# A change to a kernel

A Trainium2 kernel in raw Bass. Each change is traced through the code before it is run; then its result is given, and at the end why.

## The inputs

From the reference program:

~~~python
D_MODEL = 1024
BATCH = 1
SEQ = 512
DEPTH = 1
N_HEADS = 8
QK_NOPE_DIM = 64
QK_ROPE_DIM = 32
V_HEAD_DIM = 64
Q_LORA_RANK = 256
KV_LORA_RANK = 128
ATTN_WIDTH = N_HEADS * V_HEAD_DIM
CONV_WIDTH = 512
CONV_K = 3
N_BRANCH = 2
BRANCH_WIDTH = 512
D_FF = 2816
N_SUB = 3
ROPE_THETA = 10000.0
Q_BLOCK = 128
EPS = 1e-6
IN_COLS = Q_LORA_RANK + KV_LORA_RANK + QK_ROPE_DIM + 3 * CONV_WIDTH + N_BRANCH * D_MODEL
GRID_W = 64
CTX_LEN = 256
D_FOURIER = 256
FOURIER_GROUPS = 4
D_CONV = 256
CONV_WIDTH_2 = 31
N_NA_HEADS = 8
NA_HEAD_DIM = 64
D_NA = N_NA_HEADS * NA_HEAD_DIM
WIN_ROWS = 8
WIN_COLS = 16
QKV_START = D_FOURIER + 2 * D_CONV
KV_START = QKV_START + D_NA
D_IN = QKV_START + 3 * D_NA
D_MIX = D_FOURIER + D_CONV + D_NA
D_FF_2 = 4 * D_MODEL
N_MOD = 6
RMS_EPS = 1e-6
LN_EPS = 1e-5
_drawn_inputs = setup_inputs
def setup_inputs(seed=0):
    out = dict(first_inputs(seed))
    for name, value in second_inputs(seed + 1).items():
        if name != "x":
            out[name + "_2"] = value
    return out
def setup_inputs(seed=0):
    import zlib
    import numpy as np
    out = dict(_drawn_inputs(seed))
    spreads = {}
    factors = {'b_ada': 2.979,
     'q_a_norm': 8.0,
     'kv_a_norm': 8.0,
     'q_norm_nope': 8.0,
     'k_norm_nope': 8.0,
     'q_norm_rope': 8.0,
     'k_norm_rope': 8.0,
     'norm1_g_2': 4.511,
     'conv_dw_b_2': 30.781,
     'conv_norm_g_2': 20.909,
     'conv_norm_b_2': 49.707,
     'conv_pw_b_2': 44.007,
     'na_rpb_2': 8.0,
     'norm2_g_2': 3.664}
    for name, (base, spread) in spreads.items():
        noise = np.random.default_rng([zlib.crc32(name.encode()), seed]).standard_normal(out[name].shape)
        drawn = base * np.exp(spread * noise) if base else spread * noise
        out[name] = __import__('jax').numpy.asarray(drawn.astype(out[name].dtype))
    for name, factor in factors.items():
        out[name] = (out[name] * factor).astype(out[name].dtype)
    return out
~~~

## The kernel

This version passes the check below. Parts that the changes do not touch are left out, as marked.

~~~python
import numpy as np
import concourse.bass as bass
from concourse import mybir
from contextlib import ExitStack, contextmanager
F32 = mybir.dt.float32
F32R = mybir.dt.float32r
I32 = mybir.dt.int32
ALU = mybir.AluOpType
ACT = mybir.ActivationFunctionType
AX = mybir.AxisListType
P = 128
D = 1024
KC = D // P
S = 512
TT = S // P
CTX = 256
FF = 2816
EPS, LN_EPS = 1e-6, 1e-5
H = 8
DN, DR, DV = 64, 32, 64
DQ = DN + DR
QR, KR = 256, 128
CW, CK = 512, 3
COLS, ROWS = 64, 8
WIN = 16
QC = 16
KW = 32
NEAR = (0, QC // 2, QC // 2 + WIN, 2 * WIN)
VARIANT = (0, 1, 1, 2)
RPB_R, RPB_C = 2 * ROWS - 1, 2 * WIN - 1
SPAN = (ROWS - 1) * RPB_C + KW + WIN
BIAS_BANKS = (2, 3, 5)
SPAN_IN = SPAN - SPAN % 16
CW2, CK2 = 256, 31
PAD2 = CK2 // 2
DH = 64
# ... lines 37 to 40 left out
RING = 4
LEAD = 3
STRIP = KC * P
GEM = 256
GEM_RING = 4
# ... lines 46 to 48 left out
U_FFN0 = 0
U_LATENT = U_FFN0 + FFN_STRIPS
U_CONV = U_LATENT + 4
U_GATE = U_CONV + 12
U_BRANCH = U_GATE + 16
U_OUT = U_BRANCH + KC
# ... lines 55 to 57 left out
U_OUT2 = U_IN2 + 18
U_MLP = U_OUT2 + KC
MLP_PARTS = 4
STRIPS = U_MLP + MLP_PARTS * 2 * KC
V_NORM, V_N1G, V_N2G, V_FIN = 0, 24, 32, 40
V_QA, V_KVA, V_DWB, V_LNG, V_LNB, V_PWB, V_CONV, V_ROWS = 48, 50, 51, 53, 55, 57, 59, 71
C_1, C_2, C_CTX = 0, 8, 16
M_2, M_CTX, M_COLS = 72, 120, 136
A_1, A_2, A_CTX, A_COLS = 0, 24, 40, 48
class Tally:
    def __init__(self, sem):
        self.sem, self.n, self.it, self.per, self.start = sem, 0, None, 0, 0
    def enter(self, it, per):
        self.it, self.per, self.start = it, per, self.n
    def leave(self, times):
        assert self.n == self.start + self.per, (self.sem, self.n, self.start, self.per)
        self.n, self.it = self.start + self.per * times, None
    def add(self, k=1):
        self.n += k
        return self.n if self.it is None else self.it * self.per + self.n
@contextmanager
def loop(eng, times, *tallies):
    if times == 1:
        yield 0
        return
    with eng.Fori(0, times) as it:
        for t, per in tallies:
            t.enter(it, per)
        yield it
        for t, per in tallies:
            t.leave(times)
def block_pair_kernel(nc, a, out):
    with ExitStack() as ctx:
        place = [(nc.sbuf_base + 63) // 64 * 64]
        def sb(name, shape, dt=F32, over=None):
            size = int(np.prod(shape[1:])) * 4
            offset = place[0] if over is None else over
            if over is None:
                place[0] += (size + 63) // 64 * 64
            t = nc.alloc_sbuf_tensor_at(name, shape, dt, offset=offset)
            where[name] = offset
            return t
        where = {}
        X = sb("X", [P, KC * S])
        H_HI = sb("H_HI", [P, KC * S], F32R)
        H_LO = sb("H_LO", [P, KC * S], F32R)
        place[0] += 64
        COL3 = sb("COL3", [P, 2 * CK2])
        CSIL = sb("CSIL", [P, 3 * KC])
        RMS = sb("RMS", [P, 2 * TT])
        A_HI = sb("A_HI", [P, KC * S], F32R)
        A_LO = sb("A_LO", [P, KC * S], F32R)
        RAW = sb("RAW", [P, RING * STRIP])
# ... lines 111 to 117 stand in the diff
        FLIP = sb("FLIP", [P, P])
        SUM32 = sb("SUM32", [P, 32])
        MOD = sb("MOD", [P, M_COLS])
        AMOD = sb("AMOD", [P, A_COLS])
        GHALF = sb("GHALF", [P, 3 * KC])
        CONST = sb("CONST", [P, 4])
        STAT = sb("STAT", [P, 256])
        FOLDED = sb("FOLDED", [P, M_COLS * 4])
        SQ = sb("SQ", [P, 2 * S])
        UN = sb("UN", [P, 2 * S])
        NRM = sb("NRM", [P, 4 * S], over=where["SQ"])
# ... lines 129 to 131 left out
        HF = sb("HF", [P, 2 * S], over=where["UN"])
        SSUM = sb("SSUM", [P, S])
# ... lines 134 to 137 left out
        GBUF = sb("GBUF", [P, GEM_RING * KC * GEM], over=scratch)
        GACC = sb("GACC", [P, 2 * GEM], over=scratch + GEM_RING * KC * GEM * 4)
        PBUF = sb("PBUF", [P, 3 * KC * GEM], over=scratch + 35 * 1024)
        GTURN = sb("GTURN", [P, GEM], over=where["GACC"] + 2 * GEM * 4)
        GATES = sb("GATES", [P, 2 * KC * S], over=scratch)
        XV = sb("XV", [P, 4 * S], over=scratch)
# ... lines 144 to 150 left out
        def small_sb(name, shape, dt=F32):
# ... lines 152 to 156 left out
        FREQ = small_sb("FREQ", [P, DR // 2])
# ... lines 158 to 177 left out
        KEYS = S + CTX
# ... lines 179 to 182 left out
        VTC = sb("VTC", [P, 4 * CTX], over=scratch + 52 * 1024)
# ... lines 184 to 190 left out
        ACC = sb("ACC", [P, 2 * S], over=where["A_HI"] + 6 * S * 4)
# ... lines 192 to 197 left out
        BIAS = sb("BIAS", [P, 3 * H * ROWS * KW], over=where["H_HI"])
# ... lines 199 to 204 left out
        PROB2 = sb("PROB2", [P, 4 * S], over=where["SQ"])
        XTOK = sb("XTOK", [P, TT * D], over=where["A_HI"])
# ... lines 207 to 213 stand in the diff
        def sem(name):
            return ctx.enter_context(nc.semaphore(name))
        raw_in = [sem(f"raw_in{i}") for i in range(RING)]
        hi_ready = sem("hi_ready")
        lo_ready = sem("lo_ready")
# ... lines 219 to 229 stand in the diff
        cols_turned = sem("cols_turned")
        cols_ready = sem("cols_ready")
# ... lines 232 to 238 stand in the diff
        stat_ready = sem("stat_ready")
        std_ready = sem("std_ready")
        diag_ready = sem("diag_ready")
        rinv_ready = sem("rinv_ready")
        un_ready = sem("un_ready")
        nhi_ready = sem("nhi_ready")
        h_ready = sem("h_ready")
        silu_ready = sem("silu_ready")
        ahi_ready = sem("ahi_ready")
        alo_ready = sem("alo_ready")
        dve_seq = sem("dve_seq")
        pool_seq = sem("pool_seq")
# ... lines 251 to 320 left out
        def chunk(t, k, n=S):
            return t[:, bass.ds(k * n, n)]
# ... lines 323 to 335 left out
        def window_bank(n):
            b = bank[4 + n % 4][:, :]
# ... lines 338 to 343 stand in the diff
        w2 = [rows_of(a["ffn_w2"][0, f]) for f in range(2)]
        w_in, w_out = rows_of(a["w_in"][0]), rows_of(a["w_out"][0])
        w_branch = rows_of(a["w_branch"][0].rearrange("g k d -> (g k) d"))
        w_ada, ada_2 = rows_of(a["w_ada"][0]), rows_of(a["ada_w_2"][0])
# ... lines 348 to 362 left out
        T_ADA = 9 * D // GEM
        T_2 = T_ADA + 6 * D // GEM
# ... lines 365 to 370 stand in the diff
                dst = strip_of(RAW, slot)[:, 0:src.shape[1] * src.shape[2]]
                sp.wait_ge(lo_ready, u + 1)
                sp.dma_start(dst.rearrange("p (k n) -> p k n", k=src.shape[1]), src).then_inc(raw_in[slot], 16)
            def load_gem(slot, src):
                dst = GBUF[:, slot * KC * GEM:(slot + 1) * KC * GEM].rearrange("p (k n) -> p k n", k=KC)
                sp.dma_start(dst, src).then_inc(gem_in[slot], 16)
# ... lines 377 to 380 left out
            def load_gem_after(slot, seq, src):
                sp.wait_ge(gem_done, seq - (GEM_RING - 1))
                load_gem(slot, src)
            def load_ffn(u, f, seq, w13, w2, src):
                for part, (c0, chunks) in enumerate(FFN_PARTS):
                    ups, tile_up, downs, tile_down = GEM_PLAN[f][part]
                    per = up_turn(ups, chunks)
                    def turn(it, first=0):
                        for j in range(2 * per):
                            col = (it * per + (j // 2 + c0)) * P + (j % 2) * FF
                            if j >= first:
                                load_strip(it * 2 * per + (u + j), (u + j) % RING, w13[:, :, bass.ds(col, P)])
# ... lines 393 to 399 stand in the diff
                        with loop(sp, chunks // per) as it:
                            turn(it)
                    u, seq = u + 2 * chunks, seq + ups
                    for m in range(KC):
                        load_strip(u + m, (u + m) % RING, w2[:, c0:c0 + chunks, m * P:(m + 1) * P])
                        if downs and m in GEM_AFTER:
# ... lines 406 to 443 stand in the diff
            sp.dma_start(FREQ[:, :], a["rope_freq"]).then_inc(head_in, 16)
            sp.dma_start(CAUSAL[:, :], a["causal"]).then_inc(head_in, 16)
            flat = a["na_rpb_2"].rearrange("a h r c -> (a h r c)")
# ... lines 447 to 497 left out
            sp.wait_ge(out_done, 16 * TT)
        @block.gpsimd
        def _(pool):
            pool.memset(IDENT[:, :], 0.0).then_inc(pool_seq, 1)
            pool.memset(ONES[:, :], 1.0).then_inc(const_ready, 1)
# ... lines 503 to 539 stand in the diff
            def wait_strip(u):
                pe.wait_ge(lo_ready, u + (1 + RING))
                pe.wait_ge(bank_free, u + 1)
# ... lines 543 to 559 left out
            def strips(u0, count, hi, lo, chunks=KC, n=S, each=None):
                with loop(pe, count // RING) as it:
                    for j in range(RING):
                        strip(it * RING + (u0 + j), (u0 + j) % RING, hi, lo, chunks, n, each=each if j == 0 else None)
            def first_strips(u0, hi, lo, each):
# ... lines 565 to 567 left out
                for k in range(KC):
# ... lines 569 to 573 left out
                    pe.wait_ge(each[2], each[3] + k + 1)
                    for s, cut in zip(slots, at):
# ... lines 576 to 581 stand in the diff
                strips(u0 + RING, count - RING, hi, lo)
            sq, sq_last, diag = Tally(sq_used), Tally(sq_ready), Tally(diag_ready)
            h, nhi, alo = Tally(h_ready), Tally(nhi_ready), Tally(alo_ready)
            h.n = alo.n = 2
            pe.sem_inc(strip_done, RING)
            def keep_warm(count, b=7):
                for _ in range(count):
                    pe.matmul(bank[b][:, 0:P], IDENT[:, :], ONES[:, :], start=True, stop=True)
            def stat(b=4, warm=4):
                pe.wait_ge(sq_used, sq.add(KC - 1))
                for t in range(TT):
                    pe.matmul(bank[b][:, t:t + 1], SSUM[:, t * P:(t + 1) * P], ONES[:, 0:1], start=t == 0, stop=False)
                keep_warm(warm)
                pe.wait_ge(sq_ready, sq_last.add(KC))
                for t in range(TT):
                    mm = pe.matmul(bank[b][:, t:t + 1], SQ[:, S + t * P:S + (t + 1) * P], ONES[:, 0:1], start=False, stop=t == TT - 1)
                mm.then_inc(stat_ready, 1)
# ... lines 599 to 605 left out
            def fold(c0, c1, tiles):
                pe.wait_ge(gem_done, tiles)
                for r in range(4):
                    mm = pe.matmul(bank[5][32 * r:32 * r + 32, c0:c1], SUM32[:, :],
                                   FOLDED[:, 4 * c0 + r:4 * c1:4], start=True, stop=True)
                mm.then_inc(mod_summed, 1)
            def normed():
                return nhi_ready, nhi.add(KC) - KC, h_ready, h.add(KC) - KC
            def widened(chunks):
# ... lines 615 to 621 stand in the diff
                    u += 2 * chunks
                    after_up[i]()
# ... lines 624 to 865 left out
            def turn_back(half):
                for t in range(TT):
                    if t == TT - 1 and half:
                        pe.wait_ge(std_ready, 6)
                    for k in range(4 * half, 4 * half + 4):
                        if t == 0:
                            pe.wait_ge(y_ready, k + 1)
                        mm = pe.transpose(bank[4 - 4 * half + t][:, k % 4 * P:(k % 4 + 1) * P],
                                          YT[:, k * S + t * P:k * S + (t + 1) * P], IDENT[:, :])
# ... lines 875 to 911 stand in the diff
            stat()
            spread()
# ... lines 914 to 920 left out
        def _(act):
# ... lines 922 to 925 left out
            def split_next(u0, it, j):
                u = u0 + j + LEAD
                if not isinstance(it, int) or it * RING + u < STRIPS:
                    split_hi(it * RING + u, u % RING, it + u // RING)
            silu, ahi, un = Tally(silu_ready), Tally(ahi_ready), Tally(un_ready)
            std, nhi, hsum = Tally(stat_ready), Tally(nhi_ready), Tally(head_sum)
            def square(k, j):
                act.activation(SQ[:, j * S:(j + 1) * S], chunk(X, k), ACT.Square).then_inc(sq_ready, 1)
            def token_rms(b=4):
                act.wait_ge(stat_ready, std.add())
                act.activation(RMS[:, 0:TT], bank[b][:, 0:TT], ACT.Sqrt, bias=CONST[:, 0:1], scale=1.0 / D).then_inc(std_ready, 1)
            def norm(shift, between=None):
                for k in range(KC):
                    act.wait_ge(un_ready, un.add())
                    act.activation(chunk(H_HI, k), chunk(NRM, k % 4), ACT.Identity,
                                   bias=MOD[:, shift + k:shift + k + 1]).then_inc(nhi_ready, 1)
# ... lines 942 to 964 stand in the diff
                    for j in range(RING):
                        split_next(u0, it, j)
# ... lines 967 to 988 left out
            def mixer1():
# ... lines 990 to 1037 left out
                def values():
                    for n in range(2 * H, 2 * H + TT, 2):
                        act.wait_ge(turned, n + 1)
                        act.activation(chunk(V, n - 2 * H), bank[4 + n % 4][:, :], ACT.Copy).then_inc(turn_act, 1)
                attend(0, lambda p: (p % TT + 1) * P, PROB, PT,
                       lambda c, src: act.activation(chunk(A_HI, c), src, ACT.Copy), values)
                with loop(act, KC // RING) as it:
                    for j in range(RING):
# ... lines 1046 to 1052 stand in the diff
                    split_next(U_CTX, 0, s)
                    act.wait_ge(strip_done, U_CTX + s + 1 + RING)
                    dst = KT2[:, s * KEYS + S:(s + 1) * KEYS] if s < 4 else chunk(VTC, s - 4, CTX)
                    act.activation(dst, bank[(U_CTX + s) % RING][:, 0:CTX], ACT.Copy).then_inc(bank_free, 1)
# ... lines 1057 to 1107 left out
                def outputs():
                    for i, m in enumerate((2, 3, 0, 1)):
# ... lines 1110 to 1112 left out
                        else:
                            ins = act.activation(chunk(A_HI, m), bank[4 + i][:, :], ACT.Identity,
                                                 bias=COL1[:, V_PWB + m - 2:V_PWB + m - 1])
# ... lines 1116 to 1122 stand in the diff
                for part in range(MLP_PARTS):
                    u = U_MLP + 2 * KC * part
                    with loop(act, KC // RING) as it:
                        for j in range(RING):
                            split_next(u, it, j)
                            act.wait_ge(strip_done, it * RING + (u + j + 1 + RING))
                            act.activation(SG[:, j % 2 * S:(j % 2 + 1) * S], bank[(u + j) % RING][:, :],
                                           ACT.Relu).then_inc(silu_ready, 1)
# ... lines 1131 to 1163 stand in the diff
            norm(48)
            u = U_FFN1
            for i, (_, chunks) in enumerate(FFN_PARTS):
                ffn_up(u, chunks)
                u += 2 * chunks
                if i == 1:
                    act.wait_ge(ctx_in, 16)
                    for t in range(2):
                        act.activation(SQ[:, :], CTOK[:, t * D:(t + 1) * D], ACT.Square,
                                       accum_out=STAT[:, 200 + t:201 + t]).then_inc(ctx_sq, 1)
# ... lines 1174 to 1180 stand in the diff
                        act.wait_ge(ctx_full, k + 1)
                        act.activation(chunk(C_HI, k, CTX), chunk(HF, k % 4, CTX), ACT.Copy).then_inc(chi_ready, 1)
# ... lines 1183 to 1191 left out
        def _(dve):
            seq = Tally(dve_seq)
            def after(ins):
                ins.then_inc(dve_seq, 1)
                dve.wait_ge(dve_seq, seq.add())
            def split_lo(u, slot):
                dve.wait_ge(hi_ready, u + 1)
                dve.tensor_tensor(strip_of(W_LO, slot), strip_of(RAW, slot), strip_of(W_HI, slot).bitcast(F32),
                                  ALU.subtract).then_inc(lo_ready, 1)
            def split_next(u0, it, j, per=RING):
                u = u0 + j + LEAD
                if not isinstance(it, int) or it * per + u < STRIPS:
                    split_lo(it * per + u, u % RING)
            silu, ahi, nhi, std = Tally(silu_ready), Tally(ahi_ready), Tally(nhi_ready), Tally(std_ready)
            hsq, hstd, rinv = Tally(head_sq), Tally(head_std), Tally(rinv_ready)
# ... lines 1207 to 1213 stand in the diff
                for k in range(KC):
                    if k < 2:
# ... lines 1216 to 1228 left out
            def gem_step(slot, seq_no, vec, at, also=None):
                dve.wait_ge(gem_in[slot], gem_of[slot].add(16))
                if not isinstance(seq_no, int) or seq_no:
                    dve.wait_ge(gem_done, seq_no)
# ... lines 1233 to 1239 stand in the diff
                after(dve.tensor_tensor(MOD[:, c0:c1], bank[5][:, c0:c1], COL2[:, bias:bias + c1 - c0], ALU.add))
            def factors(dst, scale, weight):
                return dve.scalar_tensor_tensor(out=AMOD[:, dst:dst + KC], in0=MOD[:, scale:scale + KC], scalar=1.0,
                                                in1=COL1[:, weight:weight + KC], op0=ALU.add, op1=ALU.mult)
# ... lines 1244 to 1254 left out
                def normed(k):
                    if k >= 4:
                        dve.wait_ge(h_ready, start + k - 3)
                    dve.scalar_tensor_tensor(out=chunk(NRM, k % 4), in0=chunk(X, k), scalar=AMOD[:, factor + k:factor + k + 1],
                                             in1=bank[4][:, :], op0=ALU.mult, op1=ALU.mult).then_inc(un_ready, 1)
# ... lines 1260 to 1269 left out
                        between(k // 2)
            def ffn_up(u0, chunks, ups, seq_no, vec, tile, also):
# ... lines 1272 to 1281 stand in the diff
                        dve.wait_ge(strip_done, it * 2 * per + (g + 2 + RING))
                        dve.tensor_tensor(HF[:, p * S:(p + 1) * S], SG[:, p * S:(p + 1) * S], bank[(g + 1) % RING][:, :],
                                          ALU.mult).then_inc(bank_free, 2)
                        split_next(u0, it, 2 * c + 1, 2 * per)
                        dve.wait_ge(ahi_ready, ahi.add())
                        dve.tensor_tensor(chunk(A_LO, it * per + c), HF[:, p * S:(p + 1) * S],
# ... lines 1288 to 1293 stand in the diff
                        split_next(u0, it, j)
                        dve.wait_ge(strip_done, it * RING + (u0 + j + 1 + RING))
# ... lines 1296 to 1610 left out
            def context():
# ... lines 1612 to 1614 left out
                for k in range(KC + 1):
# ... lines 1616 to 1622 left out
                    if k >= 1:
                        dve.wait_ge(chi_ready, k)
                        dve.tensor_tensor(chunk(C_LO, k - 1, CTX), chunk(HF, (k - 1) % 4, CTX),
                                          chunk(C_HI, k - 1, CTX).bitcast(F32), ALU.subtract).then_inc(clo_ready, 1)
# ... lines 1627 to 1643 stand in the diff
            norm(A_1 + 2 * KC, 48)
            ffn(U_FFN1, 1, T_ADA, C_2, 2 * KC, C_CTX, [last_gate, context_rms, second_modulation], [nothing, context, nothing])
# ... lines 1646 to 1662 left out
    turn = 2 * np.pi * np.outer(feat, feat) / DH
    two = np.kron(np.eye(2), np.cos(turn)), np.kron(np.eye(2), np.sin(turn))
    tok = np.arange(S)
    turn = 2 * np.pi * (np.outer(tok, tok) % S) / S
    scale = 1.0 / np.sqrt(S * DH)
# ... lines 1668 to 1693 left out
~~~

## The check

Each version is built for the chip and then run in the instruction-level simulator with its race detector on. The run must end, and the outputs must be finite and agree with the reference within bounds. A version can fail by a data race, a semaphore race, a deadlock, NaN or inf, wrong values, a read of memory that it has not written, or a refusal by the build. The simulator fills memory that was never written with NaN and refuses most reads of bytes that still belong to an earlier tile.

## Change 1, to the kernel above

~~~diff
--- before.py
+++ after.py
@@ -111,7 +111,6 @@
         W_HI = sb("W_HI", [P, RING * STRIP], F32R)
         W_LO = sb("W_LO", [P, RING * STRIP], F32R)
         COL1 = sb("COL1", [P, V_ROWS + 1])
-        CRAW = sb("CRAW", [P, 3 * KC])
         COL2 = sb("COL2", [P, M_CTX])
         IDENT = sb("IDENT", [P, P])
         ONES = sb("ONES", [P, P])
@@ -207,7 +206,10 @@
         ROWS1 = sb("ROWS1", [V_ROWS, P], over=where["A_LO"])
         ROWS2 = sb("ROWS2", [M_CTX, P], over=where["A_LO"] + 512)
         ROWS3 = sb("ROWS3", [2 * CK2, P], over=where["A_LO"] + 1024)
-        GROW = sb("GROW", [1, 3 * GEM], over=where["A_LO"] + 2048)
+        CROW = sb("CROW", [3 * KC, P], over=where["A_LO"] + 1536)
+        GROW = sb("GROW", [P, 2 * GEM], over=where["A_LO"] + 2048)
+        CWIDE = sb("CWIDE", [P, KC * 32], over=where["A_LO"] + 4096)
+        PBUF3 = sb("PBUF3", [P, KC * GEM], over=where["A_LO"] + 8192)
         YT = sb("YT", [P, KC * S], over=where["H_HI"])
         YTOK = sb("YTOK", [P, TT * D], over=where["A_HI"])
         bank = [ctx.enter_context(nc.psum_tensor(f"bank{i}", [P, S], F32)) for i in range(8)]
@@ -219,11 +221,16 @@
         strip_done = sem("strip_done")
         bank_free = sem("bank_free")
         rows_in = sem("rows_in")
-        x_in = sem("x_in")
+        x_in = [sem(f"x_in{i}") for i in range(TT)]
         gem_in = [sem(f"gem_in{i}") for i in range(GEM_RING)]
         gem_done = sem("gem_done")
-        pe_gem_in = [sem(f"pe_gem_in{i}") for i in range(3)]
-        pe_gem_done = sem("pe_gem_done")
+        pe_gem_in = [sem(f"pe_gem_in{i}") for i in range(4)]
+        cwide_zero = sem("cwide_zero")
+        cond_turned = sem("cond_turned")
+        xsq_done = sem("xsq_done")
+        first_raw = [sem(f"first_raw{i}") for i in range(RING)]
+        first_hi = sem("first_hi")
+        first_lo = sem("first_lo")
         grow_ready = sem("grow_ready")
         ident_ready = sem("ident_ready")
         const_ready = sem("const_ready")
@@ -232,7 +239,8 @@
         cond_in = sem("cond_in")
         cond_ready = sem("cond_ready")
         x_turned = sem("x_turned")
-        x_ready = sem("x_ready")
+        x_act = sem("x_act")
+        x_dve = sem("x_dve")
         mod_summed = sem("mod_summed")
         sq_ready = sem("sq_ready")
         sq_used = sem("sq_used")
@@ -338,6 +346,19 @@
             return b if n >= 8 else b.rearrange("p (t f) -> p t f", t=4)
         def strip_of(t, slot):
             return t[:, slot * STRIP:(slot + 1) * STRIP]
+        X_ORDER = (6, 7, 4, 5, 0, 1, 2, 3)
+        X_ACT = (0, 4, 6)
+        def first_tile(k):
+            if k < GEM_RING:
+                return GBUF[:, k * KC * GEM:(k + 1) * KC * GEM]
+            if k < GEM_RING + 3:
+                return PBUF[:, (k - GEM_RING) * KC * GEM:(k - GEM_RING + 1) * KC * GEM]
+            return PBUF3[:, :]
+        first_in = gem_in + pe_gem_in
+        def first_half(t, slot, half):
+            return t[:, slot * STRIP + half * STRIP // 2:slot * STRIP + (half + 1) * STRIP // 2]
+        def shift_and_scale(t, k):
+            return t[:, 0:2 * KC].rearrange("p (s k) -> p s k", s=2)[:, :, k:k + 1]
         def rows_of(w):
             return w.rearrange("(k p) n -> p k n", p=P)
         w13 = [rows_of(a["ffn_w13"][0, f]) for f in range(2)]
@@ -365,6 +386,14 @@
         rpb = nc.dram_tensor("rpb_padded", (2 * WIN + H * RPB_R * RPB_C,), F32, kind="Internal").ap()
         IN2_COLS = [c * P for c in (0, 1, 4, 2, 5, 3)] + [c * P for c in range(6, 18)]
         block = ctx.enter_context(nc.Block())
+        def rows(eng, done, dst, names):
+            at = 0
+            for name in names:
+                v = a[name]
+                flat = v.rearrange(" ".join("abc"[:len(v.shape)]) + " -> (" + " ".join("abc"[:len(v.shape)]) + ")") if len(v.shape) > 1 else v
+                n = int(np.prod(v.shape)) // P
+                eng.dma_start(dst[at:at + n, :], flat.rearrange("(r p) -> r p", p=P)).then_inc(done, 16)
+                at += n
         @block.sync
         def _(sp):
             def load_strip(u, slot, src):
@@ -393,7 +422,7 @@
                             if ups and j % 2 and j // 2 < GEM_RING:
                                 load_gem_after(j // 2, it * GEM_RING + (seq + j // 2), src(tile_up(it, j // 2)))
                     if u == U_FFN0:
-                        turn(0, LEAD)
+                        turn(0, RING)
                         for it in range(1, chunks // per):
                             turn(it)
                     else:
@@ -406,38 +435,28 @@
                             g = GEM_AFTER.index(m)
                             load_gem_after(g, seq + g, src(tile_down(0, g)))
                     u, seq = u + KC, seq + downs
-            def rows(dst, names):
-                at = 0
-                for name in names:
-                    v = a[name]
-                    flat = v.rearrange(" ".join("abc"[:len(v.shape)]) + " -> (" + " ".join("abc"[:len(v.shape)]) + ")") if len(v.shape) > 1 else v
-                    n = int(np.prod(v.shape)) // P
-                    sp.dma_start(dst[at:at + n, :], flat.rearrange("(r p) -> r p", p=P)).then_inc(rows_in, 16)
-                    at += n
             def ada(t):
                 return w_ada[:, :, bass.ds(t * GEM, GEM)]
             def ada2(t):
                 return ada_2[:, :, bass.ds((t - T_ADA) * GEM, GEM)]
-            with nc.allow_non_contiguous_dma(reason="1024 numbers, 8 to a partition"):
-                for i, name in enumerate(("c", "c_2", "c_ctx_2")):
-                    v = a[name] if len(a[name].shape) > 1 else a[name].unsqueeze(0)
-                    sp.dma_start(CRAW[:, i * KC:(i + 1) * KC], v.rearrange("a (k p) -> p (a k)", p=P)).then_inc(cond_in, 16)
-            for t in range(GEM_RING):
-                load_gem(t, ada(t))
-                if t == 1:
-                    rows(ROWS1, ["norm_w", "norm1_g_2", "norm2_g_2", "final_norm_g_2", "q_a_norm", "kv_a_norm", "conv_dw_b_2",
-                                 "conv_norm_g_2", "conv_norm_b_2", "conv_pw_b_2", "conv_w"])
-                    rows(ROWS2, ["b_ada", "ada_b_2"])
-                    rows(ROWS3, ["conv_dw_w_2"])
-                    for i in range(TT):
-                        sp.dma_start(XTOK[:, i * D:(i + 1) * D], a["x"][0, i * P:(i + 1) * P, :]).then_inc(x_in, 16)
-                else:
-                    i = (0, None, 1, 2)[t]
-                    sp.dma_start(PBUF[:, i * KC * GEM:(i + 1) * KC * GEM].rearrange("p (k n) -> p k n", k=KC),
-                                 ada(5 + i)).then_inc(pe_gem_in[i], 16)
-            load_gem_after(0, GEM_RING, ada(GEM_RING))
-            for j in range(LEAD):
-                load_strip(U_FFN0 + j, j, w13[0][:, :, j // 2 * P + j % 2 * FF:j // 2 * P + j % 2 * FF + P])
+            def load_chunk(k):
+                tile = first_tile(k).rearrange("p (k s n) -> p k s n", k=KC, s=2)
+                for i in range(2):
+                    sp.dma_start(tile[:, :, i, :], w_ada[:, :, i * D + k * P:i * D + (k + 1) * P]).then_inc(first_in[k], 16)
+            def load_halves(half):
+                for j in range(RING):
+                    src = w13[0][:, half * KC // 2:(half + 1) * KC // 2, j // 2 * P + j % 2 * FF:j // 2 * P + j % 2 * FF + P]
+                    sp.dma_start(first_half(RAW, j, half).rearrange("p (k n) -> p k n", k=KC // 2),
+                                 src).then_inc((first_raw, raw_in)[half][j], 16)
+            for i in range(TT):
+                sp.dma_start(XTOK[:, i * D:(i + 1) * D], a["x"][0, i * P:(i + 1) * P, :]).then_inc(x_in[i], 16)
+            load_chunk(0)
+            load_halves(0)
+            for k in range(1, 4):
+                load_chunk(k)
+            load_halves(1)
+            for k in range(4, KC):
+                load_chunk(k)
             load_ffn(U_FFN0, 0, 8, w13[0], w2[0], ada)
             with nc.allow_non_contiguous_dma(reason="512 positions, one to a partition"):
                 sp.dma_start(POS[:, :], a["positions"].rearrange("a (t p) -> p (a t)", p=P)).then_inc(head_in, 16)
@@ -503,37 +522,35 @@
             pool.memset(CONST[:, 0:1], EPS).then_inc(const_ready, 1)
             pool.memset(CONST[:, 1:2], LN_EPS).then_inc(const_ready, 1)
             pool.memset(RPB[:, H * SPAN_IN:], 0.0)
-            pool.memset(SSUM[:, :], 0.0).then_inc(pool_seq, 1)
+            pool.memset(CWIDE[:, :], 0.0).then_inc(cwide_zero, 1)
             pool.wait_ge(pool_seq, 1)
             pool.affine_select(out=IDENT[:, :], in_=IDENT[:, :], compare_op=ALU.not_equal, fill=1.0, base=0,
                                pattern=[[-1, P]], channel_multiplier=1).then_inc(ident_ready, 1)
             pool.wait_ge(ident_ready, 1)
             pool.tensor_tensor(SUM32[:, :], IDENT[:, 0:32], IDENT[:, 32:64], ALU.add).then_inc(pool_seq, 1)
             for i in (2, 3):
-                pool.wait_ge(pool_seq, i + 1)
+                pool.wait_ge(pool_seq, i)
                 pool.tensor_tensor(SUM32[:, :], SUM32[:, :], IDENT[:, 32 * i:32 * i + 32], ALU.add).then_inc(pool_seq, 1)
-            pool.wait_ge(pool_seq, 5)
+            pool.wait_ge(pool_seq, 4)
             pool.sem_inc(const_ready, 1)
             pool.memset(FLIP[:, :], 0.0).then_inc(pool_seq, 1)
-            pool.wait_ge(pool_seq, 6)
+            pool.wait_ge(pool_seq, 5)
             pool.affine_select(out=FLIP[:, :], in_=FLIP[:, :], compare_op=ALU.not_equal, fill=1.0, base=1 - P,
                                pattern=[[1, P]], channel_multiplier=1).then_inc(flip_ready, 1)
             sq, seq = Tally(sq_ready), Tally(pool_seq)
-            seq.n = 6
+            seq.n = 5
             def sum_squares(clear):
                 if clear:
                     pool.wait_ge(stat_ready, clear)
-                    pool.memset(SSUM[:, :], 0.0).then_inc(pool_seq, 1)
-                    seq.add()
-                pool.wait_ge(pool_seq, seq.n)
+                pool.memset(SSUM[:, :], 0.0).then_inc(pool_seq, 1)
+                pool.wait_ge(pool_seq, seq.add())
                 for k in range(KC - 1):
                     pool.wait_ge(sq_ready, sq.add())
                     pool.tensor_tensor(SSUM[:, :], SSUM[:, :], SQ[:, k % 2 * S:(k % 2 + 1) * S], ALU.add).then_inc(pool_seq, 1)
                     pool.wait_ge(pool_seq, seq.add())
                     pool.sem_inc(sq_used, 1)
                 sq.add()
-            sum_squares(0)
-            for norms in range(1, 6):
+            for norms in range(5):
                 sum_squares(norms)
         @block.tensor
         def _(pe):
@@ -576,6 +593,29 @@
                         mm = pe.matmul(bank[s][:, :], W_HI[:, cut], chunk(lo, k), start=False, stop=k == KC - 1)
                         if k == KC - 1:
                             mm.then_inc(strip_done, 1)
+            def begin(u0, hi, lo, each):
+                for k in range(KC):
+                    if k + 1 < KC:
+                        modulate(k + 1)
+                    if k == 0:
+                        pe.wait_ge(first_hi, RING)
+                    if k == KC // 2:
+                        pe.wait_ge(lo_ready, u0 + RING + RING)
+                    pe.wait_ge(each[0], each[1] + k + 1)
+                    at = [slice(s * STRIP + k * P, s * STRIP + (k + 1) * P) for s in range(RING)]
+                    for s, cut in enumerate(at):
+                        pe.matmul(bank[s][:, :], W_HI[:, cut], chunk(hi, k), start=k == 0, stop=False)
+                    if k + 1 < KC:
+                        turn_modulation(k + 1)
+                    if k == 0:
+                        pe.wait_ge(first_lo, RING)
+                    for s, cut in enumerate(at):
+                        pe.matmul(bank[s][:, :], W_LO[:, cut], chunk(hi, k), start=False, stop=False)
+                    pe.wait_ge(each[2], each[3] + k + 1)
+                    for s, cut in enumerate(at):
+                        mm = pe.matmul(bank[s][:, :], W_HI[:, cut], chunk(lo, k), start=False, stop=k == KC - 1)
+                        if k == KC - 1:
+                            mm.then_inc(strip_done, 1)
             def new_strips(u0, count, hi, lo, each):
                 first_strips(u0, hi, lo, each)
                 strip(u0 + LEAD, (u0 + LEAD) % RING, hi, lo)
@@ -615,7 +655,10 @@
                 return alo_ready, alo.add(chunks) - chunks
             def ffn(u, after_up, after_down):
                 for i, (_, chunks) in enumerate(FFN_PARTS):
-                    if i == 0:
+                    if u == U_FFN0:
+                        begin(u, H_HI, H_LO, normed())
+                        strips(u + RING, 2 * chunks - RING, H_HI, H_LO)
+                    elif i == 0:
                         new_strips(u, 2 * chunks, H_HI, H_LO, normed())
                     else:
                         strips(u, 2 * chunks, H_HI, H_LO)
@@ -875,37 +918,45 @@
                     mm.then_inc(y_turned, 1)
             def nothing():
                 pass
-            def modulate(i):
-                pe.wait_ge(pe_gem_in[i], 16)
-                for k in range(KC):
-                    mm = pe.matmul(bank[(6, 7, 5)[i]][0:1, 0:GEM], CSIL[:, C_1 + k:C_1 + k + 1],
-                                   PBUF[:, (i * KC + k) * GEM:(i * KC + k + 1) * GEM], start=k == 0, stop=k == KC - 1)
-                mm.then_inc(pe_gem_done, 1)
+            def modulate(k):
+                pe.wait_ge(first_in[k], 32)
+                tile = first_tile(k)
+                for i in range(KC):
+                    g = i % 4
+                    mm = pe.matmul(bank[6 + k % 2][32 * g:32 * g + 32, 0:GEM], CWIDE[:, 32 * i:32 * i + 32],
+                                   tile[:, i * GEM:(i + 1) * GEM], start=i < 4, stop=i >= 4)
+                mm.then_inc(gem_done, 1)
+            def turn_modulation(k):
+                pe.wait_ge(grow_ready, k + 1)
+                for i in range(2):
+                    at = k % 2 * GEM + i * P
+                    mm = pe.matmul(bank[5][:, i * KC + k:i * KC + k + 1], GROW[:, at:at + P], ONES[:, 0:1], start=True, stop=True)
+                mm.then_inc(mod_summed, 1)
             pe.wait_ge(ident_ready, 1)
-            pe.wait_ge(cond_ready, 1)
+            pe.wait_ge(cond_in, 16 * 3)
+            pe.transpose(bank[3][:, 0:3 * KC], CROW[:, :], IDENT[0:3 * KC, 0:3 * KC]).then_inc(cond_turned, 1)
+            for t in range(TT):
+                pe.wait_ge(x_in[t], 16)
+                for k in X_ORDER:
+                    if t == 0 and k == 3:
+                        pe.wait_ge(cond_ready, 2)
+                    mm = pe.transpose(bank[k][:, t * P:(t + 1) * P], XTOK[:, t * D + k * P:t * D + (k + 1) * P], IDENT[:, :])
+                    if t == TT - 1:
+                        mm.then_inc(x_turned, 1)
+            pe.wait_ge(const_ready, 4)
+            pe.wait_ge(rows_in, 16 * 14)
+            pe.wait_ge(x_dve, 3)
+            for at, rows, n in ((16, ROWS1, V_ROWS), (128, ROWS2, M_CTX), (256, ROWS3, 2 * CK2)):
+                pe.transpose(bank[5][:, at:at + n], rows[:, :], IDENT[0:n, 0:n]).then_inc(cols_turned, 1)
+            pe.wait_ge(x_act, 1)
             modulate(0)
-            pe.wait_ge(x_in, 16 * TT)
-            for k in range(KC):
-                if k >= RING:
-                    pe.wait_ge(x_ready, k - RING + 1)
-                for t in range(TT):
-                    mm = pe.transpose(bank[k % RING][:, t * P:(t + 1) * P], XTOK[:, t * D + k * P:t * D + (k + 1) * P],
-                                      IDENT[:, :])
-                mm.then_inc(x_turned, 1)
-            modulate(1)
-            pe.wait_ge(const_ready, 4)
-            stat(warm=0)
-            pe.wait_ge(x_ready, KC)
-            pe.wait_ge(rows_in, 16 * 14)
-            for b, rows, dst in ((0, ROWS1, V_ROWS), (1, ROWS2, M_CTX), (2, ROWS3, 2 * CK2)):
-                pe.transpose(bank[b][:, 0:dst], rows[:, :], IDENT[0:dst, 0:dst]).then_inc(cols_turned, 1)
-            modulate(2)
             spread(warm=0)
-            pe.wait_ge(grow_ready, 3)
-            for c in range(3 * GEM // P):
-                pe.matmul(bank[5][:, 10 + c:11 + c], GROW[0:1, c * P:(c + 1) * P], ONES[0:1, 0:1], start=True, stop=True)
-            fold(0, 10, 5)
-            keep_warm(8)
+            keep_warm(4)
+            pe.wait_ge(cols_ready, 1)
+            turn_modulation(0)
+            pe.wait_ge(x_act, len(X_ACT))
+            pe.wait_ge(x_dve, KC - len(X_ACT))
+            keep_warm(4)
             ffn(U_FFN0, [lambda: fold(16, 24, 12),
                          nothing, lambda: fold(24, 64, 32)], [nothing] * 3)
             mixer1()
@@ -942,23 +993,32 @@
                     if between is not None and k % 2:
                         between(k // 2)
             def ffn_up(u0, chunks):
-                with loop(act, chunks // 2) as it:
+                def turn(it, u0, c0, split=0):
                     for p in range(2):
-                        split_next(u0, it, 2 * p)
-                        split_next(u0, it, 2 * p + 1)
+                        for j in (2 * p, 2 * p + 1):
+                            if j >= split:
+                                split_next(u0, it, j)
                         g = u0 + 2 * p
                         act.wait_ge(strip_done, it * RING + (g + 1 + RING))
                         act.activation(SG[:, p * S:(p + 1) * S], bank[g % RING][:, :], ACT.Silu).then_inc(silu_ready, 1)
                         act.wait_ge(bank_free, it * RING + (g + 2 + RING))
-                        act.activation(chunk(A_HI, it * 2 + p), HF[:, p * S:(p + 1) * S], ACT.Copy).then_inc(ahi_ready, 1)
-            def down(u0, squares):
-                if squares:
+                        act.activation(chunk(A_HI, it * 2 + (c0 + p)), HF[:, p * S:(p + 1) * S], ACT.Copy).then_inc(ahi_ready, 1)
+                if u0 == U_FFN0:
+                    turn(0, u0, 0, split=1)
+                    with loop(act, chunks // 2 - 1) as it:
+                        turn(it, u0 + RING, 2)
+                else:
+                    with loop(act, chunks // 2) as it:
+                        turn(it, u0, 0)
+            def down(u0, squares=None):
+                if squares is not None:
                     for k in range(KC + 1):
                         if k < KC:
                             split_next(u0, 0, k)
                         if k:
                             act.wait_ge(bank_free, u0 + k + RING)
-                            act.wait_ge(sq_used, squares + k - 2)
+                            if squares + k > 2:
+                                act.wait_ge(sq_used, squares + k - 2)
                             square(k - 1, (k - 1) % 2)
                     return
                 with loop(act, KC // RING) as it:
@@ -1046,7 +1106,7 @@
                         split_next(U_BRANCH, it, j)
                         act.wait_ge(merged, it * RING + (j + 1))
                         act.activation(chunk(H_HI, it * RING + j), UN[:, j % 2 * S:(j % 2 + 1) * S], ACT.Copy).then_inc(mhi_ready, 1)
-                down(U_OUT, 2 * (KC - 1))
+                down(U_OUT, KC - 1)
             def mixer2():
                 act.wait_ge(gem_done, T_2)
                 def context_strip(s):
@@ -1116,7 +1176,7 @@
                         ins.then_inc(mix_hi, 1)
                 attend(1, lambda p: S, PROB2, PT2,
                        lambda c, src: act.activation(by_rows(chunk(A_HI, 4 + c)), by_tiles(src), ACT.Copy), outputs)
-                down(U_OUT2, 4 * (KC - 1))
+                down(U_OUT2, 3 * (KC - 1))
             def mlp():
                 token_rms()
                 norm(M_2 + 3 * KC)
@@ -1131,33 +1191,54 @@
                             act.wait_ge(bank_free, it * RING + (u + j + 1 + RING))
                             act.activation(chunk(A_HI, it * RING + j), HF[:, j % 2 * S:(j % 2 + 1) * S],
                                            ACT.Copy).then_inc(ahi_ready, 1)
-                    down(u + KC, 5 * (KC - 1) if part == MLP_PARTS - 1 else 0)
-            act.wait_ge(cond_in, 16 * 3)
-            act.activation(CSIL[:, :], CRAW[:, :], ACT.Silu).then_inc(cond_ready, 1)
+                    down(u + KC, 4 * (KC - 1) if part == MLP_PARTS - 1 else None)
+            rows(act, cond_in, CROW, ["c", "c_2", "c_ctx_2"])
+            rows(act, rows_in, ROWS2, ["b_ada", "ada_b_2"])
+            rows(act, rows_in, ROWS1, ["norm_w", "norm1_g_2", "norm2_g_2", "final_norm_g_2", "q_a_norm", "kv_a_norm", "conv_dw_b_2",
+                                       "conv_norm_g_2", "conv_norm_b_2", "conv_pw_b_2", "conv_w"])
+            rows(act, rows_in, ROWS3, ["conv_dw_w_2"])
+            act.wait_ge(cond_turned, 1)
+            act.wait_ge(cwide_zero, 1)
+            act.activation(CSIL[:, :], bank[3][:, 0:3 * KC], ACT.Silu).then_inc(cond_ready, 1)
+            act.activation(CWIDE[:, :].rearrange("p (k i) -> p k i", i=32)[:, :, 0], bank[3][:, 0:KC], ACT.Silu).then_inc(cond_ready, 1)
+            def copy_x(n):
+                act.wait_ge(x_turned, n + 1)
+                act.activation(chunk(X, X_ORDER[n]), bank[X_ORDER[n]][:, :], ACT.Copy).then_inc(x_act, 1)
+            def first_rows(k):
+                act.wait_ge(gem_done, k + 1)
+                if k >= 2:
+                    act.wait_ge(mod_summed, k - 1)
+                act.activation(GROW[:, k % 2 * GEM:(k % 2 + 1) * GEM], bank[6 + k % 2][:, 0:GEM], ACT.Copy).then_inc(grow_ready, 1)
+            def first_halves(half):
+                for j in range(RING):
+                    act.wait_ge((first_raw, raw_in)[half][j], 16)
+                    act.activation(first_half(W_HI, j, half), first_half(RAW, j, half),
+                                   ACT.Copy).then_inc((first_hi, hi_ready)[half], 1)
+            for t in range(TT):
+                act.wait_ge(x_in[t], 16)
+                act.activation(SQ[:, :], XTOK[:, t * D:(t + 1) * D], ACT.Square, accum_out=STAT[:, 208 + t:209 + t]).then_inc(xsq_done, 1)
+                act.wait_ge(xsq_done, t + 1)
+            copy_x(X_ACT[0])
+            act.activation(RMS[:, 0:TT], STAT[:, 208:208 + TT], ACT.Sqrt, bias=CONST[:, 0:1], scale=1.0 / D).then_inc(std_ready, 1)
+            for n in X_ACT[1:]:
+                copy_x(n)
+            act.sem_inc(bank_free, RING)
+            first_rows(0)
+            first_halves(0)
+            def between_chunks(k):
+                if k + 1 < KC:
+                    first_rows(k + 1)
+                if k == 1:
+                    first_halves(1)
             for k in range(KC):
-                act.wait_ge(x_turned, k + 1)
-                act.activation(chunk(X, k), bank[k % RING][:, :], ACT.Copy).then_inc(x_ready, 1)
-                act.wait_ge(x_ready, k + 1)
-                if k >= 2:
-                    act.wait_ge(sq_used, k - 1)
-                square(k, k % 2)
-            token_rms()
-            for i, (dst, b) in enumerate(((COL1[:, 0:V_ROWS], 0), (COL2[:, :], 1), (COL3[:, :], 2))):
-                act.wait_ge(cols_turned, i + 1)
-                act.activation(dst, bank[b][:, 0:dst.shape[1]], ACT.Copy).then_inc(cols_ready, 1)
-            act.sem_inc(bank_free, RING)
-            for u in range(LEAD):
-                act.wait_ge(raw_in[u], 16)
-                act.activation(strip_of(W_HI, u), strip_of(RAW, u), ACT.Copy).then_inc(hi_ready, 1)
-            for i in range(3):
-                act.wait_ge(pe_gem_done, i + 1)
-                act.activation(GROW[:, i * GEM:(i + 1) * GEM], bank[(6, 7, 5)[i]][0:1, 0:GEM], ACT.Copy).then_inc(grow_ready, 1)
-            norm(0)
+                act.wait_ge(un_ready, un.add())
+                act.activation(chunk(H_HI, k), chunk(NRM, k % 4), ACT.Identity, bias=MOD[:, k:k + 1]).then_inc(nhi_ready, 1)
+                between_chunks(k)
             u = U_FFN0
             for i, (_, chunks) in enumerate(FFN_PARTS):
                 ffn_up(u, chunks)
                 u += 2 * chunks
-                down(u, KC - 1 if i == 2 else 0)
+                down(u, 0 if i == 2 else None)
                 u += KC
             mixer1()
             token_rms()
@@ -1174,7 +1255,7 @@
                         act.wait_ge(ctx_sq, t + 1)
                     act.activation(STAT[:, 200:202], STAT[:, 200:202], ACT.Sqrt, bias=CONST[:, 0:1],
                                    scale=1.0 / D).then_inc(ctx_std, 1)
-                down(u, 3 * (KC - 1) if i == 2 else 0)
+                down(u, 2 * (KC - 1) if i == 2 else None)
                 u += KC
                 if i == 1:
                     for k in range(KC):
@@ -1207,7 +1288,12 @@
             gem_seq = KC + 2
             h_own, alo_own = Tally(h_ready), Tally(alo_ready)
             h_own.n = alo_own.n = 2
+            for _ in range(KC):
+                nhi.add()
+                h_own.add()
             gem_of = [Tally(gem_in[i]) for i in range(GEM_RING)]
+            for t in gem_of:
+                t.add(32)
             def gem_tile(slot, vec, at):
                 g = GBUF[:, slot * KC * GEM:(slot + 1) * KC * GEM]
                 acc = GACC[:, 0:GEM], GACC[:, GEM:]
@@ -1233,7 +1319,7 @@
                 if also is not None:
                     after(gem_tile(slot, also, at + (T_2 - T_ADA)))
                 gem_tile(slot, vec, at).then_inc(gem_done, 1)
-            summed = [0]
+            summed = [KC]
             def mod_columns(c0, c1, bias):
                 summed[0] += 1
                 dve.wait_ge(mod_summed, summed[0])
@@ -1272,10 +1358,11 @@
                 gem, per = [], up_turn(ups, chunks)
                 if ups:
                     gem = [(t, 16) for t in gem_of] + [(seq, 4 * gem_seq + (2 * (gem_seq + 1) if also is not None else 0))]
-                with loop(dve, chunks // per, (silu, per), (ahi, per), (alo_own, per), *gem) as it:
+                def turn(it, skip=False):
                     for c in range(per):
                         p, g = c % 2, u0 + 2 * c
-                        split_next(u0, it, 2 * c, 2 * per)
+                        if c or not skip:
+                            split_next(u0, it, 2 * c, 2 * per)
                         dve.wait_ge(alo_ready, alo_own.add(0) - 1)
                         alo_own.add()
                         dve.wait_ge(silu_ready, silu.add())
@@ -1288,6 +1375,13 @@
                                           chunk(A_HI, it * per + c).bitcast(F32), ALU.subtract).then_inc(alo_ready, 1)
                         if ups and c < GEM_RING:
                             gem_step(c, it * GEM_RING + (seq_no + c), vec, tile(it, c), also if c % 2 else None)
+                if u0 == U_FFN0:
+                    turn(0, skip=True)
+                    for it in range(1, chunks // per):
+                        turn(it)
+                else:
+                    with loop(dve, chunks // per, (silu, per), (ahi, per), (alo_own, per), *gem) as it:
+                        turn(it)
             def down(u0, gate, gate0, seq_no=0, vec=None, tile=None, gem_at=()):
                 def turn(it, strips):
                     for j in strips:
@@ -1627,17 +1721,44 @@
             dve.sem_inc(lo_ready, RING)
             dve.sem_inc(h_ready, 2)
             dve.sem_inc(alo_ready, 2)
-            dve.wait_ge(cond_ready, 1)
-            for t in range(5):
-                gem_step(t % GEM_RING, t, C_1, t)
+            def copy_x(n):
+                dve.wait_ge(x_turned, n + 1)
+                dve.tensor_copy(chunk(X, X_ORDER[n]), bank[X_ORDER[n]][:, :]).then_inc(x_dve, 1)
+            for n in (1, 2, 3):
+                copy_x(n)
             token_factors()
-            for u in range(LEAD):
-                split_lo(u, u)
-            dve.wait_ge(cols_ready, 2)
-            mod_columns(0, 16, 0)
-            after(factors(A_1, KC, V_NORM))
-            dve.sem_inc(gem_done, 3)
-            norm(A_1, 0)
+            for n in (5, 7):
+                copy_x(n)
+            dve.wait_ge(cols_turned, 3)
+            for dst, at in ((COL1[:, 0:V_ROWS], 16), (COL2[:, :], 128), (COL3[:, :], 256)):
+                ins = dve.tensor_copy(dst, bank[5][:, at:at + dst.shape[1]])
+            ins.then_inc(cols_ready, 1)
+            dve.wait_ge(cols_ready, 1)
+            dve.wait_ge(x_act, len(X_ACT))
+            dve.wait_ge(x_dve, KC - len(X_ACT))
+            def first_halves(half):
+                for j in range(RING):
+                    dve.wait_ge((first_hi, hi_ready)[half], j + 1)
+                    dve.tensor_tensor(first_half(W_LO, j, half), first_half(RAW, j, half), first_half(W_HI, j, half).bitcast(F32),
+                                      ALU.subtract).then_inc((first_lo, lo_ready)[half], 1)
+            for k in range(KC):
+                dve.wait_ge(mod_summed, k + 1)
+                after(dve.tensor_tensor(shift_and_scale(MOD, k), shift_and_scale(bank[5], k), shift_and_scale(COL2, k), ALU.add))
+                after(dve.scalar_tensor_tensor(out=AMOD[:, A_1 + k:A_1 + k + 1], in0=MOD[:, KC + k:KC + k + 1], scalar=1.0,
+                                               in1=COL1[:, V_NORM + k:V_NORM + k + 1], op0=ALU.add, op1=ALU.mult))
+                if k == 0:
+                    dve.wait_ge(rinv_ready, rinv.add())
+                if k >= 4:
+                    dve.wait_ge(h_ready, 2 + k - 3)
+                dve.scalar_tensor_tensor(out=chunk(NRM, k % 4), in0=chunk(X, k), scalar=AMOD[:, A_1 + k:A_1 + k + 1],
+                                         in1=bank[4][:, :], op0=ALU.mult, op1=ALU.mult).then_inc(un_ready, 1)
+                if k == 0:
+                    first_halves(0)
+                dve.wait_ge(nhi_ready, k + 1)
+                dve.scalar_tensor_tensor(out=chunk(H_LO, k), in0=chunk(NRM, k % 4), scalar=MOD[:, k:k + 1],
+                                         in1=chunk(H_HI, k).bitcast(F32), op0=ALU.add, op1=ALU.subtract).then_inc(h_ready, 1)
+                if k == 1:
+                    first_halves(1)
             ffn(U_FFN0, 0, 8, C_1, 0, None, [first_gate, nothing, mixer_modulation], [nothing] * 3)
             mixer1()
             token_factors()
~~~

### Trace

**Step 1, the diff in order.**
- CRAW goes. CROW (A_LO+1536), GROW (+2048, 2 KiB), CWIDE (+4096, 1 KiB) and PBUF3 (+8192, 8 KiB) lie over A_LO.
- `x_in` becomes four semaphores and `pe_gem_in` four. `x_act`, `x_dve`, `xsq_done`, `cwide_zero`, `cond_turned`, `first_raw`, `first_hi` and `first_lo` are new. `x_ready` and `pe_gem_done` go.
- SP loads x, eight shift/scale weight tiles, and four strips in halves. `rows` moves to the ScalarE queue.
- Pool clears CWIDE early, drops one `pool_seq` count and runs five sums instead of six.
- PE gets `begin`, a new `modulate`, `turn_modulation`, and X transposes over banks 0..7.
- ScalarE takes token squares from XTOK, half splits, first rows; `squares` offsets fall by 7.
- VectorE takes part of the X copies, the column copies and a chunkwise first norm. Its first `ffn_up` is unrolled.

**Step 2, overlays.** A_LO holds 16384 bytes. ROWS1..3 and CROW occupy 0..2047, GROW 2048..4095, CWIDE 4096..5119, PBUF3 8192..16383. They are disjoint. The first A_LO write is VectorE's in `ffn_up`, after `strip_done`. `begin` raises that at k=7, behind `modulate(7)` and `turn_modulation(7)`, both issued at k=6, and matmuls complete in order. XTOK over A_HI is read by PE and by ScalarE before `x_turned` and `xsq_done`; A_HI is written after the strips.

**Step 3, conditioning.** `rows(act, cond_in, ...)` makes three DMAs, so 48 means all have landed. The CROW transpose fills bank 3 columns 0..23. Could an X transpose overwrite them? `if t == 0 and k == 3: pe.wait_ge(cond_ready, 2)` stands before the first write of bank 3, after both Silu reads. CWIDE zeros come from Pool, then `act.wait_ge(cwide_zero, 1)`. The CONST memsets precede CWIDE's on Pool. Completion of an instruction takes all eight cores, and each core works in order, so `cwide_zero` also covers the EPS that the Sqrt reads.

**Step 4, Pool counts.** IDENT 1, first SUM32 2, i=2 waits 2 and makes 3, i=3 waits 3 and makes 4, FLIP memset makes 5. `seq.n = 5`, and the SSUM memset makes 6, which is what `seq.add()` returns. `sum_squares(norms)` with 0..4 waits for stat 1..4 on the later four. Five stats remain: FFN0, OUT, FFN1, OUT2, MLP. Their offsets 0, 7, 14, 21 and 28 match. With offset 0, k=1 and 2 wait for nothing, and k=3 waits for 1, which frees slot 0. `std_ready` is 1+5=6, as `turn_back` expects.

**Step 5, X and its banks.** X_ORDER is (6,7,4,5,0,1,2,3). `x_turned` rises only at t=3, in that order. ScalarE copies n=0,4,6 (chunks 6,0,2), VectorE n=1,2,3,5,7 (7,4,5,1,3): all eight. Bank 5 is rewritten after `x_dve` 3, bank 4 likewise, bank 6 after `x_act` 1; banks 0..3 after 3 and 5. `keep_warm` uses bank 7, already copied. VectorE waits for both counts before reading X.

**Step 6, column vectors.** ROWS1 has 11 DMAs, ROWS2 2, ROWS3 1: 14. Columns 16..86, 128..247, 256..317 fit bank 5. Only the third copy raises `cols_ready`, but the VectorE queue is FIFO and the wait is for its completion. A later wait for a higher `cols_ready` value would hang; none is printed, and the omitted mixer lines cannot be checked.

**Step 7, modulation arithmetic.** The tile stores, for each contraction block i, 128 shift and 128 scale columns, which is `tile[:, i*GEM:(i+1)*GEM]`. Blocks g and g+4 accumulate in quadrant g; `start=i < 4` clears only bits of its own bank × quadrant, as the Trainium skill's PSUM page says. Is the sum of quadrants complete? CWIDE's other 31 columns are zero, so rows 32g+1.. are written as zero, and the product with ONES adds four partials. Destinations k and 8+k match `shift_and_scale`, COL2 and the norm factor.

**Step 8, bank 5 shared by PE and VectorE.** Can `turn_modulation(k+1)` write while VectorE reads column k? It waits for `grow_ready` k+2. ScalarE raises that in `first_rows(k+1)`, after it waited for `un_ready` k+1, and VectorE raises that after its `after(...)` read of bank 5. Hence the read is finished for k=0, 3 and 6 alike. Columns 16.. are protected at k=0 by `cols_ready`.

**Step 9, banks 6 and 7, GROW.** `modulate(2)` rewrites bank 6 at k=1; `turn_modulation(0)` already waited for `grow_ready` 1. `modulate(7)` rewrites bank 7 after `grow_ready` 6. `first_rows(2)` waits for `mod_summed` 1, so GROW slot 0 has been read. The pattern holds to k=7 (`mod_summed` 6).

**Step 10, is there a cycle?** k=0: PE runs `modulate(1)`, then needs `nhi_ready` 1. VectorE needs `mod_summed` 1, given before `begin`, and `rinv_ready`. ScalarE needs `un_ready` 1, then `gem_done` 2, already issued. PE's `h_ready` 3 is 2 preset plus one. k=1: ScalarE's `first_rows(2)` needs `gem_done` 3, issued at PE k=1, before any wait for chunk 1. Then it splits half 1, VectorE follows, and PE asks `lo_ready` 8 only at k=4. k=7 has no next tile. No cycle.

**Step 11, strip hand-over.** `lo_ready` goes 4 to 8. SP begins at strip 4 with wait 5, which is strip 0's second half. `raw_in[j]` is 16 from that half, so the next load makes 32. ScalarE skips j=0, VectorE `2*c=0`: strip 3 is split once on each side. ScalarE's loop then uses u0+4 and chunk 2. `bank_free` is 4, then +2 per pair; its wait for strips 4 and 5 is 10, matching.

**Step 12, gem ring.** Each of `gem_in[0..3]` reaches 32 and `t.add(32)` mirrors it, so the next wait is 48. SP's reload of slot 0 waits for `gem_done` 5. VectorE's step 8 waits for 8, so PE's and VectorE's increments cannot mix. `summed = [KC]` makes the first fold 9, correct after eight turns. CSIL reaches VectorE through `cond_ready`, `x_turned`.

**Step 13, VectorE norm.** NRM slot reuse at k=4 waits for `h_ready` 3, chunk 0 finished, which includes ScalarE's read. `nhi` advances to 8, `h_own` to 10. MOD writes go through `after`. STAT 208..211 are ordered by `xsq_done`. Whether the omitted `token_factors` touches those columns is not shown.

**Step 14, weighing.** No fault follows from the printed lines. The riskiest access is bank 5, closed by the chain `un_ready` → `grow_ready` → `turn_modulation`. What remains is unseen waits on `cols_ready` and the omitted helpers. The forecast is that the version passes.

Verdict before the run: it passes the check (chance of passing: 80 in 100).

### Result

The version passed the check. It also gave the right result on a Trainium2 chip.

## Why change 1 passed

A near version failed with a data race:

~~~text
PsumBankConflict: PSUM bank conflict (core 0): DVE READ(bank5) and the earlier PE WRITE(bank5) both use PSUM bank 5, partitions 0-31, and nothing orders them: the earlier instruction is PE instruction #35 and engine DVE is only synchronized with PE instructions through #34.
Prior Instruction I-1794 :  PE Matmult out=[dt.float32@bank5_set+128:[[512, 128], [1, 120]]] in=[dt.float32@IDENT_62_set:[[128, 120], [1, 120]], dt.float32@ROWS2_136_set:[[128, 120], [1, 128]]] start_tensor_calc=True stop_tensor_calc=True is_transpose=True tile_size=(128, 128) tile_position=(0, 0)  update:S[cols_turned]++1
[cut]
~~~

From that version to this one:

~~~diff
--- before.py
+++ after.py
@@ -953,4 +953,5 @@
             spread(warm=0)
             keep_warm(4)
+            pe.wait_ge(cols_ready, 1)
             turn_modulation(0)
             pe.wait_ge(x_act, len(X_ACT))
@@ -1729,6 +1730,6 @@
             for n in (5, 7):
                 copy_x(n)
-            for i, (dst, at) in enumerate(((COL1[:, 0:V_ROWS], 16), (COL2[:, :], 128), (COL3[:, :], 256))):
-                dve.wait_ge(cols_turned, i + 1)
+            dve.wait_ge(cols_turned, 3)
+            for dst, at in ((COL1[:, 0:V_ROWS], 16), (COL2[:, :], 128), (COL3[:, :], 256)):
                 ins = dve.tensor_copy(dst, bank[5][:, at:at + dst.shape[1]])
             ins.then_inc(cols_ready, 1)
~~~

Bank 5 is where this could most easily have broken. PE turns ROWS1, ROWS2 and ROWS3 into columns 16, 128 and 256 of that one bank, and VectorE copies them out. The deciding rule is in the message and on the Trainium skill's PSUM page: two engines must be ordered per bank and 32-partition quadrant, even at disjoint columns.

The near version waited `dve.wait_ge(cols_turned, i + 1)`. Its first copy could therefore read bank 5 after one transpose, while the ROWS2 transpose was unordered. The message names exactly that write, I-1794, with ROWS2 as operand and 120 columns at offset 128. It says DVE is synchronized only through PE #34, while this write is #35. The passing version has `dve.wait_ge(cols_turned, 3)` before any of the three copies.

The other changed line, `pe.wait_ge(cols_ready, 1)`, holds `turn_modulation(0)`, the next printed PE write to bank 5, until the third copy completes. The VectorE queue is in order, so the earlier two are covered. The message does not show that pair; its failure alone is not run. Later chunks are held by the chain `un_ready`, `first_rows`, `grow_ready`, `turn_modulation(k + 1)`.

The trace in hindsight. Step 8 rightly closes the later bank 5 writes against VectorE's reads, with `cols_ready` for k=0, but that is not the pair that the message names. Step 6 has a gap: it checks that columns 16..86, 128..247 and 256..317 fit and when `cols_ready` rises, but never tests the second and third transposes against VectorE's first copy. `dve.wait_ge(cols_turned, 3)` closes that and is not quoted. Step 14 names bank 5 but credits only the later chain. Steps 6 and 13 left unseen `cols_ready` waits and `token_factors` open; the result settles that neither broke the run. The recounts of 8 strip halves, `lo_ready` 8, `bank_free` 10, gem wait 48 and the first fold's 9 agree with the code.

To carry over. When several PE writes and another engine's reads are packed into one PSUM bank at disjoint columns, check that the first read waits for the last write, and that the next PE write to the bank waits for the last read.
